# A change to a kernel

A Trainium2 kernel in raw Bass. Each change is traced through the code before it is run; then its result is given, and at the end why.

## The inputs

From the reference program:

~~~python
D_MODEL = 1024
BATCH = 1
SEQ = 256
DEPTH = 1
A_HEADS = 8
A_HEAD_DIM = 64
A_WIDTH = A_HEADS * A_HEAD_DIM
MOBA_BLOCK = 256
MOBA_TOPK = 3
MOBA_Q_CHUNK = 32
B_HEADS = 8
B_NOPE = 64
B_ROPE = 32
B_V = 64
B_WIDTH = B_HEADS * B_V
Q_LORA = 256
KV_LORA = 128
MLA_Q_BLOCK = 128
PEER_HEADS = 8
PEER_NKEYS = 128
PEER_EXPERTS = PEER_NKEYS * PEER_NKEYS
PEER_HALF = 128
PEER_QDIM = 2 * PEER_HALF
PEER_TOPK = 16
PEER_TOKEN_CHUNK = 128
ROPE_THETA = 10000.0
RMS_EPS = 1e-6
IN_WIDTHS = (A_WIDTH, A_WIDTH, A_WIDTH, Q_LORA, KV_LORA, B_ROPE, D_MODEL, D_MODEL)
IN_TOTAL = 3 * A_WIDTH + Q_LORA + KV_LORA + B_ROPE + 2 * D_MODEL
DEPTH_2 = 2
PLE_DIM = 256
N_EVEN = (DEPTH_2 + 1) // 2
N_ODD = DEPTH_2 // 2
A_WIDTH_2 = D_MODEL // 2
A_GROUPS = 4
A_GROUP_DIM = A_WIDTH_2 // A_GROUPS
A_CHUNK = 128
B_HEADS_2 = 4
B_HEAD_DIM = (D_MODEL // 2) // B_HEADS_2
B_WIDTH_2 = B_HEADS_2 * B_HEAD_DIM
B_CONV = 4
B_CHUNK = 64
C_HEADS = 8
C_HEAD_DIM = D_MODEL // (2 * C_HEADS)
Q_BLOCK = 128
def setup_inputs(seed=0):
    out = dict(first_inputs(seed))
    for name, value in second_inputs(seed + 1).items():
        if name != "x":
            out[name + "_2"] = value
    return out
def setup_inputs(seed=0):
    import zlib
    import numpy as np
    out = dict(_drawn_inputs(seed))
    spreads = {}
    factors = {'mix_norm_g': 7.725,
     'q_norm_g': 8.0,
     'kv_norm_g': 8.0,
     'ffn_norm_g': 26.08,
     'gmlp_v_gain_2': 3.643,
     'gdn_a_log_2': 3.092,
     'attn_q_gain_2': 2.991,
     'attn_k_gain_2': 3.301,
     'diff_lambda_2': 5.582,
     'ln_ple_2': 5.002}
    for name, (base, spread) in spreads.items():
        noise = np.random.default_rng([zlib.crc32(name.encode()), seed]).standard_normal(out[name].shape)
        drawn = base * np.exp(spread * noise) if base else spread * noise
        out[name] = __import__('jax').numpy.asarray(drawn.astype(out[name].dtype))
    for name, factor in factors.items():
        out[name] = (out[name] * factor).astype(out[name].dtype)
    return out
~~~

## The kernel

This version passes the check below. Parts that the changes do not touch are left out, as marked.

~~~python
from contextlib import ExitStack
import math
import numpy as np
import concourse.bass as bass
from concourse import mybir
F32 = mybir.dt.float32
F32R = mybir.dt.float32r
BF16 = mybir.dt.bfloat16
U32 = mybir.dt.uint32
I32 = mybir.dt.int32
ACT = mybir.ActivationFunctionType
ALU = mybir.AluOpType
AX_X = mybir.AxisListType.X
P = 128
SEQ, D = 256, 1024
NT = SEQ // P
KD = D // P
# ... lines 18 to 25 left out
PE_H, NKEYS, TOPK = 8, 128, 16
# ... lines 27 to 34 left out
RING = 4
# ... lines 36 to 58 left out
def chunk_plan():
# ... lines 60 to 78 left out
    cols("u", "expert_u", range(NKEYS))
    rows("v", "expert_v", range(NKEYS), 0, D)
# ... lines 81 to 84 left out
    for layer in range(2):
# ... lines 86 to 94 left out
        for f in range(D_FF // P + 1):
            if f < D_FF // P:
                plan.append((f"w_mlp1_{layer}", "col", f, 0, D))
# ... lines 98 to 105 left out
U0, V0 = FIRST["u"], FIRST["v"]
HALF = NKEYS // 2
QUAD = 4
STEPS = SEQ // QUAD
LOOPED = HALF - 4
MLP_SKIP = 3
MLP_ROUNDS = (D_FF // P - 2) // 2
LOOPS = {U0: NKEYS // 4, V0: NKEYS // 4}
# ... lines 114 to 139 left out
SHARED = {
# ... lines 141 to 154 left out
    **share("small_act", [("trig", 1), ("crms", 2), ("best_exp", 1), ("alog", 1), ("sp_exp", 1), ("beta", 1),
# ... lines 156 to 158 left out
    **share("small_dve", [("angles", 1), ("rope_a", 1), ("cn", 1), ("cT", 3), ("y", 4), ("best", 1), ("picks", 1),
# ... lines 160 to 167 left out
def program(nc, ins, out):
    ctx = ExitStack()
    with ctx:
        base = -(-nc.sbuf_base // 32) * 32
        def at(name, offset, shape, dtype=F32):
            return nc.alloc_sbuf_tensor_at(name, shape, dtype, offset=base + offset)
        sems = {}
        def sem(name):
            name = SHARED.get(name, (name, 0))[0]
            if name not in sems:
                sems[name] = ctx.enter_context(nc.semaphore(name))
            return sems[name]
        def upto(name, value):
            return value + SHARED.get(name, (name, 0))[1]
        KB = 1024
        BIG, HT, MISC = 48 * KB, 176 * KB, 192 * KB
# ... lines 184 to 191 stand in the diff
            t = at(name, misc_at[0], shape, dtype)
            misc_at[0] += -(-size // 32) * 32
            return t
        ident = small("ident", [P, P])
        iota_row = small("iota_row", [P, P])
        cols = small("cols", [P, C_ALL])
        GT_AT = misc_at[0]
        gT = small("gT", [P, SEQ])
        small("spare", [P, SEQ])
        i1T = small("i1T", [P, SEQ], BF16)
        i2T = small("i2T", [P, SEQ], BF16)
        HOT2 = misc_at[0]
        hot2 = small("hot2", [P, 2, 4, NKEYS])
# ... lines 205 to 207 left out
        hot1 = small("hot1", [P, 2, 4, NKEYS])
        small("spare2", [P, SEQ])
        W0_hi = at("W0_hi", HOT2, [P, 2, SEQ], F32R)
        W0_lo = at("W0_lo", HOT1, [P, 2, SEQ], F32R)
        causal = at("causal", GT_AT, [P, 3 * P])
        causal1 = at("causal1", HOT2 + 2 * KB, [P, 3 * P])
        WST = at("WST", HOT2, [P, M_G, P])
        masks = at("masks", GT_AT, [P, 6, P])
        ones = at("ones", HOT2 + 3 * KB + KB // 2, [P, P])
        dist = at("dist", IS1, [P, 3 * P])
# ... lines 218 to 239 left out
        def big(name, kb, shape, dtype=F32):
            assert kb * KB + 4 * int(np.prod(shape[1:])) <= 128 * KB, name
            return at(name, BIG + int(kb * KB), shape, dtype)
        X = big("X", 120, [P, NT, D])
# ... lines 244 to 271 left out
        act_e = big("act_e", 0, [P, NKEYS, SEQ])
        QPT = big("QPT", 64, [P, 16, SEQ])
        KST = big("KST", 80, [P, 16, NKEYS])
        SC = big("SC", 88, [P, NT, 16, NKEYS])
        tk_s2 = big("tk_s2", 104, [P, 256])
# ... lines 277 to 279 left out
        tk_bv = big("tk_bv", 111, [P, NT, PE_H, TOPK])
        tk_bp = big("tk_bp", 112, [P, NT, PE_H, TOPK], U32)
        tk_pa = big("tk_pa", 113, [P, 2, NT, PE_H, TOPK], U32)
        tk_pf = big("tk_pf", 115, [P, 2, NT, PE_H, TOPK])
        tk_c = big("tk_c", 117, [P, 256])
        tk_sel = big("tk_sel", 118, [P, 2, NT, PE_H, TOPK])
        tk_e = big("tk_e", 96, [P, PE_H, TOPK, TOPK])
        W_hi = at("W_hi", HT, [P, 4, SEQ], F32R)
        W_lo = at("W_lo", HT + 12 * KB, [P, 4, SEQ], F32R)
        XB = at("XB", HT + 4 * KB, [P, NT, D])
# ... lines 290 to 354 left out
        acc = [ctx.enter_context(nc.psum_tensor(f"acc{i}", [P, 512], F32)) for i in range(4)]
        col = [ctx.enter_context(nc.psum_tensor(f"col{i}", [P, 512], F32)) for i in range(2)]
        mb = [ctx.enter_context(nc.psum_tensor(f"mb{i}", [P, 512], F32)) for i in range(2)]
        norm_banks = [col[0], col[1], mb[0], mb[1]]
        H_q = [mb[i][:, 0:SEQ] for i in range(2)]
        solve_banks = [col[1]] + acc + [col[0]]
        map_scale = [col[0][:, 8 * i:8 * i + 8] for i in range(3)]
        map_mask = [col[0][:, P * (i + 1):P * (i + 2)] for i in range(3)]
# ... lines 363 to 367 left out
            return banks_of(turn)[k // 2][:, (k % 2) * SEQ:(k % 2 + 1) * SEQ]
        def gain_of(turn, k):
            n = 8 * GAINS.index(TURNS[turn]) + k
            return cols[:, n:n + 1]
        def have_rstd(eng, which, t=NT - 1):
            eng.wait_ge(sem("rstd"), NT * which + t + 1)
        iota_ps = acc[0][:, 0:P]
        first_ps = acc[0][:, P:P + SEQ]
# ... lines 376 to 381 stand in the diff
        head_gain = col[1][:, 0:2 * C_DH]
        sp_x, sp_d, sp_r = stat[:, 40:48], sq32[:, 0:8], sq32[:, 16:24]
        sp_a, sp_e, sp_u, sp_l, sp_low, sp_sum = (mb[1][:, 8 * i:8 * i + 8] for i in range(6))
        block = ctx.enter_context(nc.Block())
        def src_of(j):
            name, kind, b, c0, width = PLAN[j]
            if kind == "col":
                return ins[name][b]
# ... lines 390 to 401 left out
        for g in GROUPS:
            if g.startswith("mlp"):
                last_of[g] = FIRST[g] + 2 * D_FF // P - 1
            else:
                last_of[g] = FIRST[g]
                while last_of[g] + 1 < len(PLAN) and last_of[g] + 1 not in FIRST.values():
                    last_of[g] += 1
        def acc_full(eng, g, bank):
            if bank < 3:
                eng.wait_ge(sem("acc_full"), 3 * GROUPS.index(g) + bank + 1)
            else:
                used(eng, last_of[g])
        def used(eng, j, i=0):
            eng.wait_ge(sem(f"used{j % RING}"), upto(f"used{j % RING}", j // RING + i + 1))
        @block.sync
        def _(sp):
            sp.dma_start(X[:, 0, :], x_dram[:, 0, :]).then_inc(sem("x0_in"), 16)
            sp.dma_start(cols[:, :], ins["cols"]).then_inc(sem("cols_in"), 16)
            def load(j, src=None, i=0):
                s = j % RING
                use = j // RING + i
                if j >= RING:
# ... lines 424 to 431 left out
            while j < len(PLAN):
                if j == RING:
# ... lines 434 to 442 left out
                if j == FIRST["zba"]:
                    used(sp, V0 + 1)
                    sp.wait_ge(sem("x_spilled"), 16)
                    sp.dma_start(XB[:, :, :], x_spill).then_inc(sem("x_back"), 16)
                    sp.wait_ge(sem("gate"), STEPS)
# ... lines 448 to 451 left out
                if j in LOOPS:
                    with sp.Fori(0, LOOPS[j]) as i:
                        for q in range(4):
                            name, kind, b = PLAN[j + q][:3]
                            n = i * (PLAN[j + 4 + q][2] - b) + b
                            src = ins[name][n] if kind == "col" else ins[name][bass.ds(n * P, P), :]
# ... lines 458 to 462 left out
            for b in range(4):
                t, c = b // 2, slice((b % 2) * 512, (b % 2 + 1) * 512)
# ... lines 465 to 469 left out
        def _(pe):
            mm = nc.tensor.matmul
            def chunk_in(j, i=0):
                pe.wait_ge(sem(f"hi{j % RING}"), upto(f"hi{j % RING}", j // RING + i + 1))
                pe.wait_ge(sem(f"lo{j % RING}"), upto(f"lo{j % RING}", j // RING + i + 1))
            def row_chunk(j, i, hi, lo, first, last, freed=None, second_half=None, order=range(NT),
                          t0_freed=None, by_half=False, freed_at=lambda t, n: 2 * t + n + 1):
                s = j % RING
                chunk_in(j, i)
# ... lines 479 to 481 left out
                for i, (t, n) in enumerate(turns):
# ... lines 483 to 490 left out
                    mm(o, hi(t), w_hi[:, s, a:b], start=first, stop=False)
                    mm(o, hi(t), w_lo[:, s, a:b], start=False, stop=False)
                    m = mm(o, lo(t), w_hi[:, s, a:b], start=False, stop=last)
                    if last and i < 3:
                        m.then_inc(sem("acc_full"), 1)
                m.then_inc(sem(f"used{s}"), 1)
# ... lines 497 to 512 left out
            def col_chunk(j, i, bank, norm=None, hi=hT_hi, lo=hT_lo):
                s = j % RING
                chunk_in(j, i)
                wh = w_hi[:, s, :].rearrange("p (k n) -> p k n", k=KD)
                wl = w_lo[:, s, :].rearrange("p (k n) -> p k n", k=KD)
                o = col[bank][:, 0:SEQ]
                for k in range(KD):
                    if norm is not None:
                        block_in(norm, k)
                    mm(o, wh[:, k, :], hi[:, k, :], start=k == 0, stop=False)
                    mm(o, wh[:, k, :], lo[:, k, :], start=False, stop=False)
                    m = mm(o, wl[:, k, :], hi[:, k, :], start=False, stop=k == KD - 1)
                m.then_inc(sem(f"used{s}"), 1)
# ... lines 526 to 538 left out
            def block_in(norm, k):
                pe.wait_ge(sem("hT"), KD * norm + k + 1)
# ... lines 541 to 577 left out
            def scores(u):
# ... lines 579 to 584 left out
                mm(col[u % 2][:, P:3 * P], q[:, P:2 * P], k, start=True, stop=True).then_inc(
                    sem("scores"), 1)
# ... lines 587 to 593 left out
            def values(u, pt, v, o, done):
                mm(o(0), pt[:, 0:P], v(0), start=True, stop=True)
                mm(o(1), pt[:, P:2 * P], v(0), start=True, stop=False)
                mm(o(1), pt[:, 2 * P:3 * P], v(1), start=False, stop=True).then_inc(sem(done), 1)
            def head_values(u):
# ... lines 599 to 606 left out
                values(u, PT[:, u % 2, :], v,
# ... lines 608 to 628 left out
            def gate_b(u):
                j, kk = FIRST["gb"] + u // 2, u % 2
                s, k = j % RING, 2 * (u // 2 % 4) + u % 2
                if u == 0:
                    pe.wait_ge(sem("kv_act"), 2)
                if kk == 0:
                    chunk_in(j)
                w = slice(kk * 512, kk * 512 + 512)
                for t in range(NT):
                    if u == 8:
                        pe.wait_ge(sem("ev_gb"), upto("ev_gb", t + 1))
                    rows_ = slice(t * P, (t + 1) * P)
                    mm(acc[2 + t][:, :], hT_hi[:, k, rows_], w_hi[:, s, w], start=u % 8 == 0, stop=False)
                    mm(acc[2 + t][:, :], hT_hi[:, k, rows_], w_lo[:, s, w], start=False, stop=False)
                    m = mm(acc[2 + t][:, :], hT_lo[:, k, rows_], w_hi[:, s, w], start=False,
# ... lines 644 to 646 left out
                if kk:
                    m.then_inc(sem(f"used{s}"), 1)
            scores(0)
            scores(1)
            row_group("kvup", "ev_qup", *from_c(2))
            for u in range(A_H + B_H):
# ... lines 653 to 658 left out
                if u + 2 < A_H + B_H:
                    scores(u + 2)
# ... lines 661 to 692 left out
            def key_scores(b):
# ... lines 694 to 697 left out
                for t in range(NT):
                    if 2 * b + t >= 2:
                        pe.wait_ge(sem("sc"), 2 * b + t - 1)
                    for q in range(4):
                        n = 4 * b + q
                        m = mm(mb[t][:, q * P:(q + 1) * P], QPT[:, n, t * P:(t + 1) * P],
# ... lines 704 to 706 left out
            for n in range(16):
                if n == 2:
                    for t in range(NT):
                        have_rstd(pe, R_QUERY, t)
                        m = mm(acc[2][:, t * P:(t + 1) * P],
                               rstd[:, t:t + 1].to_broadcast([P, P]), ident[:, :],
                               start=True, stop=True)
                    m.then_inc(sem("rq_row"), 1)
                if n >= 2:
                    pe.wait_ge(sem("qp"), n - 1)
                col_chunk(FIRST["query"] + n, 0, n % 2, norm=T_QUERY if n == 0 else None,
                          hi=hq_hi, lo=hq_lo)
                if n in (5, 8, 12):
                    key_scores((5, 8, 12).index(n))
# ... lines 721 to 728 stand in the diff
                    pe.wait_ge(sem("gated"), s - 1)
                for t in range(QUAD):
                    m = mm(mb[s % 2][:, t * P:(t + 1) * P], hot2[:, s % 2, t, :],
                           hot1[:, s % 2, t, :], start=True, stop=True)
                m.then_inc(sem("gate"), 1)
            def v_round(r, first=False, last=False):
                for q in range(4):
                    n = r * 4 + q
                    hi, lo = (W0_hi, W0_lo) if first and q < 2 else (W_hi, W_lo)
                    pe.wait_ge(sem("W_hi"), n + 1)
                    pe.wait_ge(sem("W_lo"), n + 1)
                    row_chunk(V0 + q, r, lambda t: hi[:, q, t * P:(t + 1) * P],
                              lambda t: lo[:, q, t * P:(t + 1) * P],
                              first and q == 0, last and q == 3,
                              second_half=(lambda: pe.wait_ge(sem("u_gated"), STEPS))
# ... lines 744 to 754 left out
            for n in range(LOOPED, HALF):
                if n == HALF - 2:
                    pe.wait_ge(sem("sc"), 8)
                    pe.wait_ge(sem("picks"), upto("picks", 1))
                    pick_maps = [tk_bv[:, :, :, :], tk_sel[:, 0, :, :, :], tk_sel[:, 1, :, :, :]]
# ... lines 760 to 764 left out
            for s in range(STEPS):
                gates(s)
                u_chunk(s % 4, (HALF + s) // 4)
            v_round(0, first=True)
            with pe.Fori(1, NKEYS // 4 - 1) as r:
                v_round(r)
            v_round(NKEYS // 4 - 1, last=True)
# ... lines 772 to 775 left out
            for t in range(NT):
                m = mm(mb[0][:, t * P:(t + 1) * P], ones[:, :], RD[:, t, :], start=True, stop=True)
            m.then_inc(sem("r_row"), 1)
            for n in range(12):
                if n >= 2:
                    pe.wait_ge(sem("conv"), n - 1)
                col_chunk(FIRST["qkv_e"] + n, 0, n % 2)
            def token_major():
# ... lines 784 to 787 left out
                fills("tok", maps[0:4])
                for t in range(NT):
                    mm(col[t][:, 0:G_H], masks[:, 2, :], stat[:, 16 + 4 * t:20 + 4 * t], start=True,
                       stop=True).then_inc(sem("gcT"), 1)
                fills("tok", maps[4:6], n0=4)
            def decay_rows():
                pe.wait_ge(sem("ones"), 1)
                for t in range(NT):
                    pe.wait_ge(sem("diag"), t + 1)
                    mm(col[t][:, :], ones[:, :], DG[:, t, :, :].rearrange("p h f -> p (h f)"),
# ... lines 798 to 822 left out
            def out_chunk(k):
                row_chunk(FIRST["out_e"] + k, 0, lambda t: hT_hi[:, k, t * P:(t + 1) * P],
                          lambda t: hT_lo[:, k, t * P:(t + 1) * P], k == 0, k == KD - 1)
# ... lines 826 to 828 left out
            for s, (result, lhsT, rhs, need) in enumerate(SOLVE):
                if s == 4:
                    pe.wait_ge(sem("y0"), upto("y0", 1))
                if s == MIX_AT:
                    pe.wait_ge(sem("gv"), upto("gv", 1))
                    pe.wait_ge(sem("wst"), 1)
                    for t in range(NT):
                        for g in range(M_G):
                            m = mm(mb[t][:, g * P:(g + 1) * P], WST[:, g, :],
# ... lines 838 to 895 left out
            def mlp(layer, freed):
# ... lines 897 to 906 left out
                def second_product(f, j, i, first, last):
                    pe.wait_ge(sem("H"), f + 1 + f0)
                    slot = w2_slot(j)
# ... lines 910 to 922 left out
            def gated_projection(layer):
# ... lines 924 to 930 left out
                for b in range(4):
                    t, c = b // 2, slice((b % 2) * 512, (b % 2 + 1) * 512)
                    pe.wait_ge(sem(f"ev_gate{layer}"), upto(f"ev_gate{layer}", b + 1))
                    for k in range(PLE // P):
# ... lines 935 to 938 left out
                        if b == 3:
                            m.then_inc(sem(f"used{s}"), 1)
# ... lines 941 to 948 left out
            def values_w(n, k):
# ... lines 950 to 963 left out
                if kk:
                    m.then_inc(sem(f"used{s}"), 1)
# ... lines 966 to 973 left out
            def scores1(w):
# ... lines 975 to 979 left out
                mm(col[w % 2][:, P:3 * P], q[:, P:2 * P], k, start=True, stop=True).then_inc(
# ... lines 981 to 998 left out
            def out_part(n, k, t):
# ... lines 1000 to 1005 left out
                if k % 2 and t:
                    m.then_inc(sem(f"used{s}"), 1)
# ... lines 1008 to 1070 left out
        def _(act):
# ... lines 1072 to 1077 left out
            def split(j, i=0):
                s = j % RING
                act.wait_ge(sem(f"raw{s}"), upto(f"raw{s}", (j // RING + 1 + i) * 16))
# ... lines 1081 to 1083 left out
                f(w_hi[:, s, 0:w], w_raw[:, s, 0:w], ACT.Copy).then_inc(sem(f"hi{s}"), 1)
# ... lines 1085 to 1096 left out
            def turned(turn, dst=hT_hi, first=None):
                for k in range(KD):
                    if k % 2 == 0:
                        act.wait_ge(sem("xnT"), 4 * (turn - (turn > T_EXPERTS)) + k // 2 + 1)
                    f(dst[:, k, :], banks_of(turn)[k // 2][:, (k % 2) * SEQ:(k % 2 + 1) * SEQ],
                      ACT.Copy, scale=gain_of(turn, k)).then_inc(sem("hT_hi"), 1)
# ... lines 1103 to 1113 left out
            def stream_hi(name, fills=range(4)):
                for b in fills:
                    act.wait_ge(sem(name + "_T"), upto(name + "_T", b + 1))
                    f(hT_hi[:, 2 * b:2 * b + 2, :].rearrange("p k s -> p (k s)"), mb[b % 2][:, :],
# ... lines 1118 to 1123 left out
            for t in range(NT):
                act.wait_ge(sem("x1_in" if t else "x0_in"), 16)
                for h in range(2):
                    c = slice(h * 512, (h + 1) * 512)
# ... lines 1128 to 1156 left out
            def gate_b(half):
                for t in range(NT):
                    if t == 0:
                        act.wait_ge(sem("gb_full"), half + 1)
                    else:
                        used(act, FIRST["gb"] + 4 * half + 3)
                    f(GB[:, t, half * 512:(half + 1) * 512], acc[2 + t][:, :], ACT.Copy,
                      scale=rstd[:, t:t + 1]).then_inc(sem("ev_gb"), 1)
            for u in range(A_H + B_H):
# ... lines 1166 to 1168 left out
                f(Pr[:, u % 2, 0:P], Sm[:, u % 2, 0:P], ACT.Exp, bias=mx[:, u, 0:1], scale=-1.0,
                  accum_out=sums[:, u, 0:1]).then_inc(sem("exp0"), 1)
                f(Pr[:, u % 2, P:3 * P], Sm[:, u % 2, P:3 * P], ACT.Exp, bias=mx[:, u, 1:2],
# ... lines 1172 to 1210 left out
            for n in range(16):
                if n == 3:
                    for k in range(KD):
                        if k % 2 == 0:
                            act.wait_ge(sem("fullT"), k + 2)
                        f(hT_hi[:, k, :], block_of(T_EXPERTS, k), ACT.Copy).then_inc(
                            sem("hT_hi"), 1)
                split_to(FIRST["query"] + n + 4)
                if n in (6, 9, 13):
                    key_scores((6, 9, 13).index(n))
                used(act, FIRST["query"] + n)
# ... lines 1222 to 1238 stand in the diff
                if q == 1:
                    key_scores(3)
                u_chunk(q, 0)
# ... lines 1242 to 1250 stand in the diff
            for s in range(STEPS - 1):
                u_chunk_gated(s)
            def first_hi(q):
                f(W0_hi[:, q, :], act_e[:, q, :], ACT.Copy).then_inc(sem("W_hi"), 1)
            act.wait_ge(sem("gated"), STEPS)
            first_hi(0)
            first_hi(1)
            u_chunk_gated(STEPS - 1)
            def gated_hi(r, q):
                c = 4 * r + q % 4 if q < 4 else 4 * (r + 1) + q % 4
                q, n = q % 4, r if q < 4 else r + 1
                if not (isinstance(c, int) and c < 4):
                    used(act, V0 + q, n - 1)
                f(W_hi[:, q, :], act_e[:, c, :], ACT.Copy).then_inc(sem("W_hi"), 1)
# ... lines 1265 to 1269 left out
            act.wait_ge(sem("u_gated"), STEPS)
            v_round(0)
            with act.Fori(1, NKEYS // 4 - 1) as r:
                v_round(r)
            v_round(NKEYS // 4 - 1, count=2)
# ... lines 1275 to 1287 left out
            f(stat[:, 60:64], rows[:, R_ALOG:R_ALOG + 4], ACT.Exp).then_inc(sem("alog"), 1)
# ... lines 1289 to 1293 left out
            f(sp_e, sp_e, ACT.Exp).then_inc(sem("sp_exp"), 1)
# ... lines 1295 to 1319 left out
            f(egc[:, :], gc[:, :], ACT.Exp).then_inc(sem("egc"), 1)
            for t in range(NT):
                act.wait_ge(sem("gdiff"), 2 * t + 1)
                f(decA[:, t, :, :], decA[:, t, :, :], ACT.Exp, scale=-1.0).then_inc(sem("dec"), 1)
                act.wait_ge(sem("gdiff"), 2 * t + 2)
                f(decAT[:, t, :, :], decAT[:, t, :, :], ACT.Exp).then_inc(sem("dec"), 1)
                act.wait_ge(sem("glast"), t + 1)
                f(gl[:, 8 * t:8 * t + 8], gl[:, 8 * t:8 * t + 8], ACT.Exp).then_inc(sem("gl"), 1)
# ... lines 1328 to 1393 left out
            def mlp(layer):
                j0 = FIRST[f"mlp{layer}"]
                f0 = layer * D_FF // P
                def relu2(blk, j, i, s):
# ... lines 1398 to 1400 left out
                    f(H_r[:, s, :], col[s][:, 0:SEQ], ACT.Relu).then_inc(sem("relu"), 1)
# ... lines 1402 to 1441 left out
            for m, nxt in enumerate(("k1", "v1")):
# ... lines 1443 to 1448 left out
                if m == 0:
                    act.wait_ge(sem("lam_dots"), upto("lam_dots", 2))
                    f(stat[:, 2:4], stat[:, 0:2], ACT.Exp).then_inc(sem("lam_exp"), 1)
# ... lines 1452 to 1501 left out
        def _(pool):
# ... lines 1503 to 1521 left out
            def rest(j, i=0):
                s = j % RING
                pool.wait_ge(sem(f"hi{s}"), upto(f"hi{s}", j // RING + 1 + i))
# ... lines 1525 to 1529 left out
            def block_masks():
                pool.wait_ge(sem("gate"), STEPS)
# ... lines 1532 to 1578 left out
            def rotate_key():
# ... lines 1580 to 1590 left out
                g.tensor_tensor(rk[5], rk[2], rk[3], ALU.add).then_inc(sem("rope_k"), 1)
# ... lines 1592 to 1596 left out
            def rotate_queries():
# ... lines 1598 to 1609 left out
                g.tensor_tensor(x2, rq[2], rq[3], ALU.add).then_inc(sem("rope_q"), 1)
# ... lines 1611 to 1714 left out
        def _(dve):
# ... lines 1716 to 1724 left out
            def over(ap, shape, axis):
                return ap.unsqueeze(axis).to_broadcast(shape)
# ... lines 1727 to 1733 left out
            def turned(turn, hi=hT_hi, lo=hT_lo, first=None):
                for k in range(KD):
                    if k % 2 == 0:
                        dve.wait_ge(sem("hT_hi"), KD * turn + k + 2)
                    v.scalar_tensor_tensor(
# ... lines 1739 to 1741 left out
                        op0=ALU.mult, op1=ALU.subtract).then_inc(sem("hT"), 1)
# ... lines 1743 to 1808 left out
            def rotate(dst1, dst2, x1, x2, shape, axis, f0, f1, tmp, name):
# ... lines 1810 to 1815 left out
                then(v.tensor_tensor(dst2, tmp[2], tmp[3], ALU.add), name)
# ... lines 1817 to 1835 left out
            def masked(dst, src, mask, low, name):
                for t, (a, b) in enumerate(((0, P), (P, 3 * P))):
                    i = v.tensor_tensor_reduce(dst[:, a:b], src[:, a:b], mask[:, a:b], 1.0, -LOWEST,
                                               ALU.add, ALU.min, low[:, t:t + 1])
                i.then_inc(sem(name), 1)
            def branch_out(br):
# ... lines 1842 to 1844 left out
                for t in range(NT):
                    then(v.tensor_tensor(Y[:, br, t, :, :],
                                         acc[t][:, :].rearrange("p (h d) -> p h d", h=8),
                                         over(sums[:, 8 * br:8 * br + 8, t], [P, 8, 64], 2),
                                         ALU.mult), "y")
            dve.wait_ge(sem("causal"), 3)
            for u in range(A_H + B_H):
                dve.wait_ge(sem("scores"), u + 1)
                if u >= 2:
                    dve.wait_ge(sem("exp"), u - 1)
                masked(Sm[:, u % 2, :], col[u % 2], causal, mx[:, u, :], "masked")
# ... lines 1856 to 1882 left out
            for t, n, a in banks("br_a"):
                c = slice(n * 512, (n + 1) * 512)
# ... lines 1885 to 1887 left out
            def merge_gate(i):
# ... lines 1889 to 1891 left out
                else:
                    used(dve, last_of["br_b"])
# ... lines 1894 to 1898 left out
            def merge_add(i):
                t, n = halves[i]
                c = slice(n * 512, (n + 1) * 512)
                dve.wait_ge(sem("dve"), gated[i])
                v.tensor_tensor(M[:, t, c], acc[2 * t + n][:, :], M[:, t, c], ALU.add).then_inc(
# ... lines 1904 to 1917 left out
            gf = cols[:, 8 * GAINS.index("final"):8 * GAINS.index("final") + KD]
            ge = cols[:, 8 * GAINS.index("ln_e"):8 * GAINS.index("ln_e") + KD]
            then(v.tensor_tensor(ge, ge, gf, ALU.mult))
            dve.wait_ge(sem("rq_row"), 1)
            then(v.tensor_copy(RBQ[:, :], acc[2][:, 0:SEQ]))
            for k in range(KD):
                v.scalar_tensor_tensor(out=block_of(T_EXPERTS, k), in0=block_of(T_EXPERTS, k),
                                       scalar=gain_of(T_EXPERTS, k), in1=RBQ[:, :], op0=ALU.mult,
                                       op1=ALU.mult).then_inc(sem("fullT"), 1)
            for k in range(KD):
                if k % 2 == 0:
# ... lines 1929 to 1938 stand in the diff
            dve.wait_ge(sem("iota"), 1)
            dve.wait_ge(sem("hT"), KD * (T_EXPERTS + 1))
            then(v.tensor_copy(iota_ps, iota_row[:, :]))
            for b in range(4):
                for t in range(NT):
# ... lines 1944 to 1966 stand in the diff
                    e = tk_e[:, :, :, :].rearrange("p h k a -> p (h k) a")
                    then(v.tensor_tensor(
# ... lines 1969 to 2005 stand in the diff
                tok = slice(QUAD * s, QUAD * s + QUAD)
# ... lines 2007 to 2012 stand in the diff
                dve.wait_ge(sem("gelu"), HALF + s + 1)
                dve.wait_ge(sem("gate_kept"), s + 1)
                dve.wait_ge(sem("gated"), s + 1)
                e = act_e[:, HALF + s, 0:QUAD * (s + 1)]
                v.tensor_tensor(e, gelu_ps[s % 2][:, 0:QUAD * (s + 1)], e, ALU.mult).then_inc(
                    sem("u_gated"), 1)
            def gated_lo(c, q, hi=W_hi, lo=W_lo):
# ... lines 2020 to 2037 stand in the diff
                used(dve, j - RING, i)
                v.tensor_tensor(w_lo[:, s, :], w_raw[:, s, :], w_hi[:, s, :].bitcast(F32),
                                ALU.subtract).then_inc(sem(f"lo{s}"), 1)
            with dve.Fori(0, NKEYS // 4 - 1) as r:
                for q in range(4):
                    gated_lo(r * 4 + q + 2, (q + 2) % 4)
                    weight_lo(V0 + q + AHEAD, r)
            for q in range(4):
                if q < 2:
                    gated_lo(NKEYS - 2 + q, q + 2)
                weight_lo(V0 + q + AHEAD, NKEYS // 4 - 1)
# ... lines 2049 to 2053 left out
            for t in range(NT):
                have_rstd(dve, R_LAST, t)
                for h in range(2):
                    c = slice(h * 512, (h + 1) * 512)
# ... lines 2058 to 2067 left out
            then(v.tensor_tensor(th(sp_x), th(sp_a), over(rows[:, R_DT:R_DT + 4], [P, NT, 4], 1),
                                 ALU.add))
            then(v.tensor_scalar(sp_e, sp_x, -1.0, None, ALU.mult))
            then(v.tensor_tensor(sp_e, sp_e, sp_x, ALU.min), "sp")
            def softplus():
                dve.wait_ge(sem("sp_exp"), upto("sp_exp", 1))
                then(v.tensor_scalar(sp_u, sp_e, 1.0, None, ALU.add), "sp")
                then(v.tensor_scalar(sp_d, sp_u, 1.0, None, ALU.subtract))
                then(v.scalar_tensor_tensor(out=sp_low, in0=sp_d, scalar=0.0, in1=sp_e,
                                            op0=ALU.is_equal, op1=ALU.mult))
# ... lines 2078 to 2080 left out
            for n in range(12):
                if n == 2:
                    softplus()
                used(dve, FIRST["qkv_e"] + n)
                y, x = QKVF[:, n, :], col[n % 2]
# ... lines 2086 to 2088 left out
                for back in range(1, 4):
                    then(v.scalar_tensor_tensor(out=y[:, back:], in0=x[:, 0:SEQ - back],
                                                scalar=tap[3 - back], in1=y[:, back:], op0=ALU.mult,
                                                op1=ALU.add), "conv" if back == 3 else "dve")
            dve.wait_ge(sem("sp_ln"), upto("sp_ln", 1))
            then(v.tensor_tensor(sp_r, sp_r, sp_l, ALU.mult))
            then(v.tensor_tensor(sp_sum, sp_r, sp_low, ALU.add))
            then(v.scalar_tensor_tensor(out=sp_sum, in0=sp_x, scalar=0.0, in1=sp_sum, op0=ALU.max,
                                        op1=ALU.add))
            dve.wait_ge(sem("alog"), upto("alog", 1))
            then(v.tensor_scalar(sp_sum, sp_sum, -1.0, None, ALU.mult))
            then(v.tensor_tensor(th(stat[:, 16:24]), th(sp_sum),
                                 over(stat[:, 60:64], [P, NT, 4], 1), ALU.mult), "g_ready")
            token = [m[:, t, :, :].rearrange("p h d -> p (h d)") for m in (Qt, Kt, Vt)
                     for t in range(NT)]
            copies("tok", token[0:4])
# ... lines 2105 to 2107 left out
            for t in range(NT):
                dve.wait_ge(sem("gcT"), upto("gcT", t + 1))
                then(v.tensor_copy(gc[:, 4 * t:4 * t + 4], col[t][:, 0:4]), "gc")
                then(v.tensor_tensor(DG[:, t, :, :], over(ident[:, :], [P, 4, P], 1),
                                     over(col[t][:, 0:4], [P, 4, P], 2), ALU.mult), "diag")
# ... lines 2113 to 2115 left out
            for t in range(NT):
                dve.wait_ge(sem("gcrow"), upto("gcrow", t + 1))
                row = col[t][:, :].rearrange("p (h f) -> p h f", h=4)
                then(v.tensor_tensor(D0[:, t, :, :], row, over(gc[:, 4 * t:4 * t + 4], [P, 4, P], 2),
# ... lines 2120 to 2122 left out
                then(v.tensor_copy(gl[:, 8 * t:8 * t + 8].rearrange("p (c h) -> p c h", c=2),
                                   col[t][:, :].rearrange("p (h c f) -> p c h f", h=4, c=2)
# ... lines 2125 to 2128 left out
            def scale_groups(dst, src, s, name="dve"):
                then(v.tensor_tensor(groups(dst), groups(src), over(s, [P, 8, P], 2), ALU.mult),
# ... lines 2131 to 2144 left out
            for c in range(2):
                rr = slice(G_CH * c, G_CH * c + G_CH)
                then(v.tensor_copy(th(kdf[rr, :]), decAT[rr, :, :, G_CH * c + G_CH - 1]),
                     "kd_factor" if c else "dve")
            for n, (dst, src, m) in enumerate(((decA, decA, 0), (decATm, decAT, 1),
                                               (decN, decATm, 2))):
                then(v.tensor_tensor(groups(dst), groups(src), over(map_mask[m], [P, 8, P], 1),
# ... lines 2152 to 2261 left out
            def gated_projection(layer):
                turned(T_PLE[layer])
                for b in range(5):
# ... lines 2265 to 2268 left out
                    if b:
                        dve.wait_ge(sem("dve"), counts["dve"] - (b < 4))
                        t, c = (b - 1) // 2, slice(((b - 1) % 2) * 512, ((b - 1) % 2 + 1) * 512)
                        v.tensor_tensor(X[:, t, c], acc[b - 1][:, :], X[:, t, c], ALU.add).then_inc(
# ... lines 2273 to 2291 left out
            dve.wait_ge(sem("hT"), KD * (T_ODD + 1))
# ... lines 2293 to 2387 left out
            for t in range(NT):
                for n in range(2):
# ... lines 2390 to 2394 left out
                    v.tensor_tensor(X[:, t, c], (acc[2 + t], col[t])[n][:, :], X[:, t, c],
                                    ALU.add).then_inc(sem("ev_out_o"), 1)
# ... lines 2397 to 2399 left out
def kernel(**inputs):
# ... lines 2401 to 2416 left out
    keys = np.stack([a["peer_sub_keys_1"][0], a["peer_sub_keys_2"][0]], 1)
# ... lines 2418 to 2459 left out
~~~

## The check

Each version is built for the chip and then run in the instruction-level simulator with its race detector on. The run must end, and the outputs must be finite and agree with the reference within bounds. A version can fail by a data race, a semaphore race, a deadlock, NaN or inf, wrong values, a read of memory that it has not written, or a refusal by the build. The simulator fills memory that was never written with NaN and refuses most reads of bytes that still belong to an earlier tile.

## Change 1, to the kernel above

~~~diff
--- before.py
+++ after.py
@@ -184,8 +184,8 @@
         w_raw = at("w_raw", 0, [P, RING, 1024])
         w_hi = at("w_hi", 16 * KB, [P, RING, 1024], F32R)
         w_lo = at("w_lo", 32 * KB, [P, RING, 1024], F32R)
-        hT_hi = at("hT_hi", HT, [P, KD, SEQ], F32R)
-        hT_lo = at("hT_lo", HT + 8 * KB, [P, KD, SEQ], F32R)
+        hT = at("hT", HT, [P, 2, KD, SEQ], F32R)
+        hT_hi, hT_lo = hT[:, 0], hT[:, 1]
         misc_at = [MISC]
         def small(name, shape, dtype=F32):
             size = (2 if dtype == BF16 else 4) * int(np.prod(shape[1:]))
@@ -376,6 +376,7 @@
         index_ps = acc[1]
         is_ps = acc[1]
         gelu_ps = [acc[2], acc[3]]
+        sum_ps = [acc[2][:, SEQ:2 * SEQ], acc[3][:, SEQ:2 * SEQ]]
         ba = stat[:, 0:16].rearrange("p (t n) -> p t n", t=NT)
         inv1 = stat[:, 8:40].rearrange("p (w t) -> p w t", t=NT)
         head_r = col[0][:, 0:32]
@@ -721,8 +722,18 @@
             def u_chunk(q, r):
                 n = r * 4 + q
                 if not (isinstance(n, int) and n < 2):
-                    pe.wait_ge(sem("gelu"), n - 1)
-                col_chunk(U0 + q, r, q % 2)
+                    pe.wait_ge(sem("u_sum"), n - 1)
+                slot = (U0 + q) % RING
+                chunk_in(U0 + q, r)
+                wh = w_hi[:, slot, :].rearrange("p (k n) -> p k n", k=KD)
+                wl = w_lo[:, slot, :].rearrange("p (k n) -> p k n", k=KD)
+                both = col[q % 2][:, :].rearrange("p (a s) -> p a s", a=2)
+                for k in range(KD):
+                    mm(both, wh[:, k, :], hT[:, :, k, :], start=k == 0, stop=k == KD - 1,
+                       skip_group_check=True)
+                    m = mm(both[:, 0, :], wl[:, k, :], hT_hi[:, k, :], start=False,
+                           stop=k == KD - 1, skip_group_check=True)
+                m.then_inc(sem(f"used{slot}"), 1)
             def gates(s):
                 pe.wait_ge(sem("hot"), s + 1)
                 if s >= 2:
@@ -1222,17 +1233,17 @@
                 f(QPT[:, n, :], col[n % 2][:, 0:SEQ], ACT.Copy).then_inc(sem("qp"), 1)
             def u_chunk(q, r):
                 split(U0 + q + AHEAD, r)
-                used(act, U0 + q, r)
-                f(act_e[:, r * 4 + q, :], col[q % 2][:, 0:SEQ], ACT.Gelu).then_inc(sem("gelu"), 1)
+                act.wait_ge(sem("u_sum"), r * 4 + q + 1)
+                f(act_e[:, r * 4 + q, :], sum_ps[q % 2], ACT.Gelu).then_inc(sem("gelu"), 1)
             def u_chunk_gated(s):
                 n, known = HALF + s, QUAD * (s + 1)
                 split(U0 + n + AHEAD)
-                used(act, U0 + n)
+                act.wait_ge(sem("u_sum"), n + 1)
                 if s >= 2:
                     act.wait_ge(sem("u_gated"), s - 1)
-                x = f(gelu_ps[s % 2][:, 0:known], col[n % 2][:, 0:known], ACT.Gelu)
+                x = f(gelu_ps[s % 2][:, 0:known], sum_ps[s % 2][:, 0:known], ACT.Gelu)
                 if known < SEQ:
-                    x = f(act_e[:, n, known:SEQ], col[n % 2][:, known:SEQ], ACT.Gelu)
+                    x = f(act_e[:, n, known:SEQ], sum_ps[s % 2][:, known:SEQ], ACT.Gelu)
                 x.then_inc(sem("gelu"), 1)
             assert done[0] == U0 + AHEAD
             for q in range(4):
@@ -1242,9 +1253,10 @@
             with act.Fori(1, LOOPED // 4 - 1) as r:
                 for q in range(4):
                     u_chunk(q, r)
-            act.wait_ge(sem("best"), upto("best", 1))
-            f(tk_bv[:, :, :, :], tk_bv[:, :, :, :], ACT.Exp).then_inc(sem("best_exp"), 1)
             for n in range(LOOPED - 4, HALF):
+                if n == HALF - 6:
+                    act.wait_ge(sem("best"), upto("best", 1))
+                    f(tk_bv[:, :, :, :], tk_bv[:, :, :, :], ACT.Exp).then_inc(sem("best_exp"), 1)
                 u_chunk(n % 4, n // 4)
             act.wait_ge(sem("x_spilled"), 16)
             act.wait_ge(sem("pk_E"), upto("pk_E", 2))
@@ -1929,10 +1941,23 @@
                     dve.wait_ge(sem("hT_hi"), KD * T_EXPERTS + k + 2)
                 v.tensor_tensor(hT_lo[:, k, :], block_of(T_EXPERTS, k),
                                 hT_hi[:, k, :].bitcast(F32), ALU.subtract).then_inc(sem("hT"), 1)
-            def top16(values, index, scores, rest):
+            summed = [0]
+            def both_halves():
+                n = summed[0]
+                used(dve, U0 + n)
+                if n >= 2:
+                    dve.wait_ge(sem("gelu"), n - 1)
+                v.tensor_reduce(sum_ps[n % 2], col[n % 2][:, :].rearrange("p (a s) -> p s a", a=2),
+                                AX_X, ALU.add).then_inc(sem("u_sum"), 1)
+                summed[0] += 1
+            def top16(values, index, scores, rest, sum_at=None):
                 then(v.max(values[:, 0:8], scores))
                 then(v.max_index(index[:, 0:8], values[:, 0:8], scores))
+                if sum_at == 2:
+                    both_halves()
                 then(v.match_replace(rest, values[:, 0:8], scores, LOWEST))
+                if sum_at == 3:
+                    both_halves()
                 then(v.max(values[:, 8:16], rest))
                 then(v.max_index(index[:, 8:16], values[:, 8:16], rest))
             dve.wait_ge(sem("ev_wout"), upto("ev_wout", 4))
@@ -1944,23 +1969,30 @@
                     dve.wait_ge(sem("sc"), 2 * b + t + 1)
                     for n in range(4 * b, 4 * b + 4):
                         top16(tk_v[:, t, n, :], tk_i[:, t, n, :], SC[:, t, n, :], tk_s2[:, 0:NKEYS])
+                        if b >= 2:
+                            both_halves()
             index = index_ps[:, :].rearrange("p (t n a) -> p t n a", t=NT, n=16)
             first = first_ps.rearrange("p (t h a) -> p t h a", t=NT, h=PE_H)
             then(v.tensor_copy(index, tk_i[:, :, :, :]))
             for t in range(NT):
                 then(v.tensor_copy(first[:, t], tk_v[:, t, :, :].rearrange(
                     "p (h m) a -> p m h a", m=2)[:, 0]))
+            both_halves()
             for t in range(NT):
                 for h in range(PE_H):
                     then(v.tensor_tensor(tk_c[:, :].rearrange("p (a b) -> p a b", a=TOPK),
                                          over(first[:, t, h, :], [P, TOPK, TOPK], 2),
                                          over(tk_v[:, t, 2 * h + 1, :], [P, TOPK, TOPK], 1),
                                          ALU.add))
-                    top16(tk_bv[:, t, h, :], tk_bp[:, t, h, :], tk_c[:, :], tk_s2[:, :])
+                    top16(tk_bv[:, t, h, :], tk_bp[:, t, h, :], tk_c[:, :], tk_s2[:, :],
+                          2 if h % 2 else 3)
+                    if h % 2:
+                        both_halves()
             then(v.tensor_scalar(tk_pa[:, 0], tk_bp[:, :, :, :], 4, None, ALU.logical_shift_right))
             then(v.tensor_scalar(tk_pa[:, 1], tk_bp[:, :, :, :], 15, None, ALU.bitwise_and))
             then(v.tensor_copy(tk_pf[:, :, :, :, :].rearrange("p m t h k -> p (m t h k)"),
                                tk_pa[:, :, :, :, :].rearrange("p m t h k -> p (m t h k)")))
+            both_halves()
             for m in range(2):
                 for t in range(NT):
                     ix = index[:, t, :, :].rearrange("p (h m) a -> p m h a", m=2)[:, m]
@@ -1969,37 +2001,46 @@
                         e, over(tk_pf[:, m, t, :, :].rearrange("p h k -> p (h k)"),
                                 [P, PE_H * TOPK, TOPK], 2),
                         over(iota_ps[:, 0:TOPK], [P, PE_H * TOPK, TOPK], 1), ALU.is_equal))
+                    both_halves()
                     then(v.tensor_tensor(tk_e[:, :, :, :], tk_e[:, :, :, :],
                                          over(ix, [P, PE_H, TOPK, TOPK], 2), ALU.mult))
+                    both_halves()
                     then(v.tensor_reduce(tk_sel[:, m, t, :, :].rearrange("p h k -> p (h k)"), e,
                                          AX_X, ALU.add))
+                    both_halves()
             bv = tk_bv[:, :, :, :].rearrange("p t h k -> p (t h) k")
             then(v.tensor_copy(stat[:, 0:16], bv[:, :, 0]))
             then(v.tensor_tensor(bv, bv, over(stat[:, 0:16], [P, 16, TOPK], 2), ALU.subtract),
                  "best")
+            both_halves()
             dve.wait_ge(sem("best_exp"), upto("best_exp", 1))
             then(v.tensor_reduce(stat[:, 16:32], bv, AX_X, ALU.add))
             then(v.reciprocal(stat[:, 16:32], stat[:, 16:32]))
             then(v.tensor_tensor(bv, bv, over(stat[:, 16:32], [P, 16, TOPK], 2), ALU.mult), "picks")
+            while summed[0] < HALF - 2:
+                both_halves()
             dve.wait_ge(sem("pk_T"), upto("pk_T", 1))
             then(v.tensor_copy(gT[:, :], mb[0][:, 0:SEQ]))
             then(v.tensor_copy(i1T[:, :], mb[0][:, SEQ:2 * SEQ]), "pk_E")
             dve.wait_ge(sem("pk_T"), upto("pk_T", 2))
             then(v.tensor_copy(i2T[:, :], mb[1][:, 0:SEQ]), "pk_E")
-            def hot(s):
+            keys = over(iota_ps, [P, QUAD, NKEYS], 1)
+            is1 = is_ps[:, :].rearrange("p (t c) -> p t c", t=QUAD)
+            def first_hot(s):
+                if s:
+                    dve.wait_ge(sem("hot"), s)
+                tok = slice(QUAD * s, QUAD * s + QUAD)
+                v.tensor_tensor(is1, keys, over(i1T[:, tok], [P, QUAD, NKEYS], 2),
+                                ALU.is_equal).then_inc(sem("hot1"), 1)
+            def second_hot(s):
                 if s >= 2:
                     dve.wait_ge(sem("gate"), s - 1)
                 tok = slice(QUAD * s, QUAD * s + QUAD)
-                keys = over(iota_ps, [P, QUAD, NKEYS], 1)
-                is1 = is_ps[:, :].rearrange("p (t c) -> p t c", t=QUAD)
-                v.tensor_tensor(is1, keys, over(i1T[:, tok], [P, QUAD, NKEYS], 2),
-                                ALU.is_equal).then_inc(sem("hot1"), 1)
                 v.tensor_tensor(hot2[:, s % 2, :, :], keys, over(i2T[:, tok], [P, QUAD, NKEYS], 2),
                                 ALU.is_equal).then_inc(sem("hot2"), 1)
                 dve.wait_ge(sem("hot1"), s + 1)
                 v.tensor_tensor(hot1[:, s % 2, :, :], is1, over(gT[:, tok], [P, QUAD, NKEYS], 2),
                                 ALU.mult).then_inc(sem("hot"), 1)
-                dve.wait_ge(sem("hot"), s + 1)
             def apply_gates(s):
                 dve.wait_ge(sem("gate"), s + 1)
                 known = HALF + s
@@ -2007,6 +2048,7 @@
                 gate = mb[s % 2][:, :].rearrange("p (t c) -> p c t", t=QUAD)
                 v.tensor_copy(act_e[:, known:NKEYS, tok], gate[:, known:NKEYS, :]).then_inc(
                     sem("gate_kept"), 1)
+                dve.wait_ge(sem("gelu"), known)
                 e = act_e[:, 0:known, tok]
                 v.tensor_tensor(e, gate[:, 0:known, :], e, ALU.mult).then_inc(sem("gated"), 1)
             def merge(s):
@@ -2020,18 +2062,27 @@
                 dve.wait_ge(sem("W_hi"), c + 1)
                 v.tensor_tensor(lo[:, q, :], act_e[:, c, :], hi[:, q, :].bitcast(F32),
                                 ALU.subtract).then_inc(sem("W_lo"), 1)
-            hot(0)
-            hot(1)
+            first_hot(0)
+            second_hot(0)
+            both_halves()
+            first_hot(1)
+            second_hot(1)
+            both_halves()
             dve.wait_ge(sem("x_spilled"), 16)
-            dve.wait_ge(sem("gelu"), HALF)
             for s in range(STEPS):
+                if s:
+                    both_halves()
+                if s + 2 < STEPS:
+                    first_hot(s + 2)
                 apply_gates(s)
+                if s:
+                    merge(s - 1)
                 if s + 2 < STEPS:
-                    hot(s + 2)
-                if s == STEPS - 1:
-                    gated_lo(0, 0, W0_hi, W0_lo)
-                    gated_lo(1, 1, W0_hi, W0_lo)
-                merge(s)
+                    second_hot(s + 2)
+            gated_lo(0, 0, W0_hi, W0_lo)
+            gated_lo(1, 1, W0_hi, W0_lo)
+            both_halves()
+            merge(STEPS - 1)
             def weight_lo(j, i):
                 s = j % RING
                 dve.wait_ge(sem(f"hi{s}"), upto(f"hi{s}", j // RING + 1 + i))
~~~

### Trace

1. The diff, hunk by hunk.
   - `hT_hi` and `hT_lo` become views of one `hT` [P, 2, KD, SEQ] at HT.
   - `sum_ps` names columns 256 to 511 of acc[2] and acc[3].
   - PE `u_chunk` writes all 512 columns of col[q%2] and waits on the new semaphore `u_sum` instead of `gelu`.
   - ACT `u_chunk` and `u_chunk_gated` wait on `u_sum` and read `sum_ps`.
   - The ACT Exp of `tk_bv` moves into the tail loop, before chunk HALF-6.
   - DVE gains `both_halves()`, spread through top-k, index selection and picks.
   - `hot` is split into `first_hot` and `second_hot`. `apply_gates` gains a `gelu` wait. The step loop and the last merge are reordered.

2. Layout of `hT`. One half is KD*SEQ*4 = 8*256*4 = 8 KiB, so `hT[:, 1]` starts at HT + 8 KiB, where `hT_lo` stood. The bytes and writers are unchanged, and the total stays 16 KiB.

3. PE arithmetic. Is one product lost?
   - The first matmul puts wh*hi in columns 0 to 255 and wh*lo in 256 to 511. The second adds wl*hi to the first half.
   - `start=k == 0` falls on the full-bank matmul, and every later one has start False. Both halves have their bits set by that first write, so the rest accumulate.
   - The output is 512 fp32, one bank, which the Trainium skill's PSUM page permits.
   - The sum over `a` is the old three-product sum, so the values hold.

4. Legality of the reduction. `tensor_reduce` takes one PSUM input, col viewed as [P, 256, 2], and writes fp32 into `sum_ps`. VectorE may read and write PSUM at 4-byte dtypes, and only one tensor input is in PSUM. Legal.

5. Banks between ACT and DVE. Can DVE touch acc[2] while ACT uses it?
   - `both_halves` for chunk n writes bank n%2 after `dve.wait_ge(sem("gelu"), n - 1)`, so ACT has finished chunk n-2, the last user of that bank.
   - ACT reads chunk n only after `u_sum` n+1.
   - In the gated phase, `u_chunk_gated(s)` waits for `u_gated` s-1, so merge(s-2) is done before that gelu bank is rewritten.
   - Chunk n+1 uses the other bank. This closes on those three waits and the `gelu` wait in `merge`.

6. col on PE. Chunk n waits `u_sum` n-1, so the sum of chunk n-2 has finished reading. Chunks 0 and 1 follow the query chunks, and the PE lines between them are left out.

7. How many sums does DVE issue, and when? In program order, with NT = 2 and PE_H = 8:
   - The top-16 loops with b = 2 and 3 give 2*2*4 = 16. Running total 16.
   - After the `first` copies: 17.
   - Heads: each `top16` call passes 2 or 3 and so makes exactly one sum, 16 calls. The odd heads add one each, 8. Total 41.
   - After the `tk_pf` copy: 42.
   - The m and t loops: 2*2*3 = 12. Total 54.
   - After `"best"`: 55.
   - Then `dve.wait_ge(sem("best_exp"), upto("best_exp", 1))`.
   - Later, `while summed[0] < HALF - 2` reaches 62, and the two hot preparations reach 64. The step loop adds 63 and the tail adds 1, making 128. The overall total is right.

8. What does ACT need before `best_exp`?
   - Chunks 0 to 3 come from `for q in range(4)`.
   - LOOPED = 60, so `act.Fori(1, LOOPED // 4 - 1)` is Fori(1, 14). The end is exclusive, as `v_round` shows by running Fori(1, NKEYS//4 - 1) and then round NKEYS//4 - 1 by hand. That covers r = 1..13, chunks 4 to 55.
   - The tail loop starts at n = 56. The Exp is issued only at `if n == HALF - 6`, n = 58, after `u_chunk` for 56 and 57.
   - Each `u_chunk` waits `act.wait_ge(sem("u_sum"), r * 4 + q + 1)`. Chunk 54 needs 55, chunk 55 needs 56, chunk 57 needs 58.

9. Do the two meet?
   - DVE has raised `u_sum` to 55 and stands at the wait for `best_exp`. Its next `both_halves()` are below that wait.
   - ACT passes chunk 54 with `u_sum` 55, then stands at chunk 55 with r = 13, q = 3, waiting for 56.
   - `best_exp` is incremented only by the Exp further down the ACT queue. `u_sum` is incremented only by `both_halves` on DVE.
   - Neither can move. PE can run at most to chunk 56, since chunk 57 needs `u_sum` 56, so it cannot help.
   - Could `best_exp` be satisfied by an earlier increment on its shared semaphore? `upto` adds the offset of the members before it, so the wait is for this Exp itself.

10. Recheck of the count, since three more sums would be needed. The `if b >= 2` sum sits inside the n loop, so 16 holds. `top16` tests `sum_at == 2` and `sum_at == 3` separately, and one value matches only one. The three calls in the m and t loops sit inside both loops, 12. The total of 55 stands. Even with the Exp at its old place before chunk 56, ACT would need 56.

11. Is DVE able to reach 55 at all? Sum 54 (index from 0) waits `used(dve, U0 + 54)` and `gelu` 53. PE chunk 54 needs `u_sum` 53, and ACT chunk 52 needs `u_sum` 53. Both are already met, so the stall comes at the wait in step 9.

12. Remaining places.
   - `first_hot(s+2)` waits `hot` s+2, so is1 has been read by then.
   - `apply_gates(s)` needs gelu 64+s, that is chunk 63+s, which is summed just above it. ACT there needs only `u_gated` s-2, given by merge(s-3).
   - The last merge needs gelu 128, and the sum of chunk 127 is issued before it. ACT reaches that chunk after `gated` 64.
   - These waits are consistent but are never reached.

13. Weighing. No unordered access appears before the stall in the printed lines. The fault is certain on every schedule: ACT waits for `u_sum` 56 while DVE, at 55, waits for `best_exp`. The forecast is a hang in the middle of the picks, before any gate is formed.

Verdict before the run: it deadlocks (chance of passing: 3 in 100).

### Result

The version deadlocked.

~~~text
DeadlockException: Deadlock detected!
simulate(): machine quiescent with 8 timeline(s) still parked — deadlock:
  Core 0: ACT waits for DVE, DVE waits for ACT.
  The program has branches, so an instruction said to be still to come may never run.
  Core 0: ACT is stuck at I-13231 (FusedRegOps, just before kernel.py:1237): u_sum (Sem154) is 55 and must be >= 56. DVE I-11065 (TensorReduce, kernel.py:1950) would add 1, but comes 4 instructions after I-11057, where DVE is stuck; 72 more instructions would add to it.
  Core 0: DVE is stuck at I-11057 (TensorReduce, kernel.py:2017): small_act (Sem167) is 3 and must be >= 4. ACT I-7738 (Activation, kernel.py:1259) would add 1, but comes 11 instructions after I-13231, where ACT is stuck; 18 more instructions would add to it.
  Core 0: PL is stuck at I-9453 (EventSemaphore, just before kernel.py:1540): hi2 (Sem112) is 31 and must be >= 32. ACT I-7669 (Activation, kernel.py:1095) adds 1 on each pass of its loop, and ACT is stuck in that loop at I-13231; 47 more instructions would add to it.
  Core 0: SP is stuck at I-441 (EventSemaphore, just before kernel.py:431): hi2 (Sem112) is 31 and must be >= 32. ACT I-7669 (Activation, kernel.py:1095) adds 1 on each pass of its loop, and ACT is stuck in that loop at I-13231; 47 more instructions would add to it.
  Core 0: PE is stuck at I-2607 (RegisterAlu, just before kernel.py:732): u_sum (Sem154) is 55 and must be >= 56. DVE I-11065 (TensorReduce, kernel.py:1950) would add 1,
~~~

## Trying a fix

Step 9 of the trace found this: `u_sum` stands at 55 for ACT's 56, and `small_act` at 3 for DVE's 4. With Exp before chunk 58, DVE must raise `u_sum` to 58 between `"best"` and `best_exp`. Adding sums there keeps the moved Exp.

~~~diff
--- before.py
+++ after.py
@@ -2013,5 +2013,6 @@
             then(v.tensor_tensor(bv, bv, over(stat[:, 0:16], [P, 16, TOPK], 2), ALU.subtract),
                  "best")
-            both_halves()
+            while summed[0] < HALF - 6:
+                both_halves()
             dve.wait_ge(sem("best_exp"), upto("best_exp", 1))
             then(v.tensor_reduce(stat[:, 16:32], bv, AX_X, ALU.add))
~~~

The loop issues sums 54 to 57. The last needs `gelu` 56 and PE chunk 57, which need only `u_sum` 56, so `u_sum` reaches 58 and ACT reaches the Exp. PE waits for `picks` only before chunk 62, so sums 58 to 61 can follow. The later loop still ends at 62 and the total stays 128. The reordered gate steps have not yet run and may hide a fault, though their printed waits agree. Chance of passing: 86 in 100.

The patched version passed the check.

The run confirms that the picks and later gate steps complete in the simulator; the patched version was not run on a chip. The patch cures the cycle and keeps every part of the change, giving up only the placing of sums 55 to 57 after the wait. "DVE must raise `u_sum` to 58 between `"best"` and `best_exp`" is too narrow: sums before `"best"` would count too. Step 9 gave the 55 and the 56; the `small_act` values 3 and 4 come from the message. The reordered hunks were not tested alone.

## Why change 1 failed

The rule comes from the code: when an engine waits for an instruction of another engine, every increment of its own that the other engine needs before that instruction, directly or through a third engine, must stand before the wait. Increments that third engines can supply without it need not. Here ACT needed `u_sum` 58 before the moved Exp, and 56 even at the old place of the Exp, while DVE issued 55 before its wait. The kernel before the change was protected because ACT waited `used(act, U0 + q, r)`, a PE increment, and not on DVE.

A chip would hang too: the waits are real semaphore waits, and the Trainium skill's hang page names unsatisfiable waits as a cause. Not run on a chip.

The trace in hindsight. The forecast of the hang was right, and steps 7 to 9 decided it. The message bears out the offset reading in step 9.

Step 6 left the handover of col from the query chunks open, since those PE lines are not printed. The pass of the patched version settles it for the simulator only, along with the legality of the reduction and the later waits of step 12. The trace named no second fault, and the runs showed none.

To carry over. When a stage that one engine did alone is moved partly onto a second engine, count the hand-issued increments before each wait of the second engine and compare them with what the first engine's queue needs before it reaches the awaited instruction.
